# A change to a kernel

A Trainium2 kernel in raw Bass. Each change is traced through the code before it is run; then its result is given, and at the end why.

## The inputs

From the reference program:

~~~python
D_MODEL = 1024
BATCH = 1
SEQ = 2048
DEPTH = 2
CHUNK = 64
D_MIX = D_MODEL
HEAD_DIM = 64
ATT_WIDTH = D_MIX // 2
ATT_HEADS = ATT_WIDTH // HEAD_DIM
ATT_KV_HEADS = ATT_HEADS // 4
ATT_GROUP = ATT_HEADS // ATT_KV_HEADS
KV_WIDTH = ATT_KV_HEADS * HEAD_DIM
WINDOW = 128
WINDOW_CHUNKS = WINDOW // CHUNK
POOL_WIDTH = D_MIX // 4
POOL_WINDOWS = (2, 4, 8, 16)
POOL_GROUPS = len(POOL_WINDOWS)
POOL_GROUP_DIM = POOL_WIDTH // POOL_GROUPS
RET_WIDTH = D_MIX // 4
RET_HEADS = RET_WIDTH // HEAD_DIM
ROPE_BASE = 10000.0
IN_SIZES = (ATT_WIDTH, KV_WIDTH, KV_WIDTH, POOL_WIDTH, RET_WIDTH, RET_WIDTH, RET_WIDTH, RET_WIDTH)
D_IN = sum(IN_SIZES)
IN_SPLITS = [int(s) for s in np.cumsum(IN_SIZES)[:-1]]
N_EXPERTS = 32
N_EXPERT_GROUPS = 8
EXPERTS_PER_GROUP = N_EXPERTS // N_EXPERT_GROUPS
TOP_K = 2
D_EXPERT = D_MODEL // 2
EPS = 1e-6
kernel_name = "hybrid_swa_pool_retention_grouped_moe"
_drawn_inputs = setup_inputs
def setup_inputs(seed: int = 0) -> dict:
    key = jax.random.key(seed)
    ks = jax.random.split(key, 16)
    f32 = jnp.float32
    n = lambda k, shape, sc: jax.random.normal(k, shape, f32) * sc
    return {
        "x": n(ks[0], (BATCH, SEQ, D_MODEL), 1.0),
        "norm_mix": 1.0 + n(ks[1], (DEPTH, D_MODEL), 0.1),
        "w_in": n(ks[2], (DEPTH, D_MODEL, D_IN), D_MODEL ** -0.5),
        "q_norm": 1.0 + n(ks[3], (DEPTH, HEAD_DIM), 0.1),
        "k_norm": 1.0 + n(ks[4], (DEPTH, HEAD_DIM), 0.1),
        "sinks": n(ks[5], (DEPTH, ATT_HEADS), 0.5),
        "pool_w": n(ks[6], (DEPTH, POOL_GROUPS, POOL_GROUP_DIM, POOL_GROUP_DIM), POOL_GROUP_DIM ** -0.5),
        "pool_scale": 1.0 + n(ks[7], (DEPTH, POOL_WIDTH), 0.1),
        "w_out": n(ks[8], (DEPTH, D_MIX, D_MODEL), 0.5 * D_MIX ** -0.5),
        "norm_ffn": 1.0 + n(ks[9], (DEPTH, D_MODEL), 0.1),
        "router_w": n(ks[10], (D_MODEL, N_EXPERTS), D_MODEL ** -0.5),
        "router_b": n(ks[11], (N_EXPERTS,), 0.01),
        "w_gate": n(ks[12], (DEPTH, N_EXPERTS, D_MODEL, D_EXPERT), D_MODEL ** -0.5),
        "w_up": n(ks[13], (DEPTH, N_EXPERTS, D_MODEL, D_EXPERT), D_MODEL ** -0.5),
        "w_down": n(ks[14], (DEPTH, N_EXPERTS, D_EXPERT, D_MODEL), 0.5 * D_EXPERT ** -0.5),
    }
def setup_inputs(seed=0):
    import zlib
    import numpy as np
    out = dict(_drawn_inputs(seed))
    spreads = {}
    factors = {'sinks': 6.636}
    for name, (base, spread) in spreads.items():
        noise = np.random.default_rng([zlib.crc32(name.encode()), seed]).standard_normal(out[name].shape)
        drawn = base * np.exp(spread * noise) if base else spread * noise
        out[name] = __import__('jax').numpy.asarray(drawn.astype(out[name].dtype))
    for name, factor in factors.items():
        out[name] = (out[name] * factor).astype(out[name].dtype)
    return out
~~~

## The kernel

This version passes the check below. Parts that the changes do not touch are left out, as marked.

~~~python
from contextlib import ExitStack
import numpy as np
import concourse.bass as bass
from concourse import mybir
P = 128
SEQ, D, DEPTH = 2048, 1024, 2
TILES = SEQ // P
DC = D // P
DIN = 2048
HD = 64
QW, KVW, UW, RW = 512, 128, 256, 256
Q0, K0, V0 = 0, QW, QW + KVW
# ... lines 13 to 15 left out
NE, DE = 32, 512
FC = DE // P
NT = 168
WIDTHS = (NT,) * 6 + (160,) * 2 + (155,) * 2 + (150,) * 3 + (140,) * 3 + (135,) * 8 + (P,) * 8
GROUPS = tuple(-(-w // 32) for w in WIDTHS)
TURN_GROUPS = sum(GROUPS)
GATHERS = (0,) + GROUPS[1:]
LANE_GATHERS = tuple(sum(GATHERS[b::2]) for b in range(2))
REST = WIDTHS[0] - P
GMAX = max(GROUPS)
PIECE = D // 4
ROUNDS = -(-SEQ // NT)
STRIDE = ROUNDS * NT
PADS = 512
EPS = 1e-6
BIG = 1e30
# ... lines 32 to 37 left out
ALU = mybir.AluOpType
ACT = mybir.ActivationFunctionType
X = mybir.AxisListType.X
CONSTS = {}
# ... lines 42 to 49 stand in the diff
def constant_arrays():
    c = np.zeros((P, NCONST), np.float64)
    def put(name, a):
        at, n = CONSTS[name]
        c[:, at:at + n] = np.asarray(a, np.float64).reshape(P, n)
    i, j = np.arange(P)[:, None], np.arange(P)[None, :]
    put("ident", i == j)
    put("before", i < j)
    put("ones", np.ones((P, P)))
    put("causal", i <= j)
    cur, first, prev = (np.zeros((P, 4, P)) for _ in range(3))
    for n, w in enumerate(WINDOWS):
        band = (j - i >= 0) & (j - i < w)
        cur[:, n] = band / w - (i == j)
        first[:, n] = band / np.minimum(j + 1, w) - (i == j)
        prev[:, n] = (j + P - i < w) / w
    put("pool_cur", cur)
    put("pool_first", first)
    put("pool_prev", prev)
    gamma = 1.0 - 2.0 ** (-5.0 - np.arange(4))
    g = np.zeros((2, 64, 2))
    for h in range(4):
        g[h % 2, :, h // 2] = gamma[h] ** P
# ... lines 73 to 79 stand in the diff
    put("place32", np.tile(np.arange(32), (P, 1)))
# ... lines 81 to 86 stand in the diff
    ang = (np.arange(SEQ, dtype=np.float32)[:, None] * freq[None, :]).astype(np.float64)
    at = (np.arange(SEQ) % P + 1)[:, None]
    scale = np.concatenate([gamma[None] ** at, gamma[None] ** -at * HD ** -0.5], 1)
    rot = np.stack([np.cos(ang), np.sin(ang)], 1)[:, :, None, :] * scale[:, None, :, None]
    pads = np.zeros((NE * STRIDE, 2), np.int32)
    pads[:, 0] = 4 * (SEQ + np.arange(NE * STRIDE) % (PADS // 2))
    return {"consts": c.astype(np.float32), "rot": rot.reshape(SEQ, 512).astype(np.float32),
            "pads": pads}
def by_quarters(a, axis):
    n = a.ndim - axis - 1
    a = a.reshape(a.shape[:axis] + (4, DC, 32) + a.shape[axis + 1:])
    return a.swapaxes(axis + 1, axis + 2).reshape(a.shape[:axis] + (D,) + a.shape[a.ndim - n:])
def by_chunks(a):
    return a.reshape(a.shape[:-1] + (4, DC, 32)).swapaxes(-3, -2).reshape(a.shape)
def small_parameters(norm_mix, norm_ffn, q_norm, k_norm, sinks, pool_w, pool_scale, router_w, router_b):
    both = lambda a: np.concatenate([a, a], 1)[:, :, None]
    per_chunk = lambda a: a.reshape(DEPTH, -1, P).transpose(0, 2, 1)
    heads = sinks.reshape(DEPTH, 2, 2, 2).transpose(0, 2, 3, 1)
    heads = np.broadcast_to(heads[:, :, None, :, :, None], (DEPTH, 2, 64, 2, 2, 2)).reshape(DEPTH, P, 8)
    maps = np.zeros((DEPTH, 2, 64, 2, 2, 64), pool_w.dtype)
    for g in range(4):
        maps[:, g % 2, :, g // 2, g % 2] = pool_w[:, g]
    maps = maps.reshape(DEPTH, P, 2 * P)
    router = np.broadcast_to(router_w.reshape(DC, P, NE).transpose(1, 0, 2).reshape(1, P, DC * NE), (DEPTH, P, DC * NE))
# ... lines 111 to 114 left out
def program(nc, x, small, w_in, w_out, w_gate, w_up, w_down, consts_d, rot_d, pads_d, out):
    hrows = nc.dram_tensor("hrows", (SEQ + PADS, D), F32).ap()
    table = nc.dram_tensor("table", (NE * STRIDE, 2), I32).ap()
    hpieces, opieces = (t.rearrange("t (a c) -> (t a) c", a=4) for t in (hrows, out))
    with ExitStack() as ctx:
        def sb(name, cols, dt=F32):
            return ctx.enter_context(nc.sbuf_tensor(name, [P, cols], dt))
        def sem(name):
            return ctx.enter_context(nc.semaphore(name))
        bank = [ctx.enter_context(nc.psum_tensor(f"bank{i}", [P, 512], F32)) for i in range(8)]
        bA, bB, bC, bD, bE, bF, bIP0, bIP1 = bank
        bIP = [bIP0, bIP1]
        cst = sb("cst", NCONST)
        def const(name, p0=0, p1=P):
            at, n = CONSTS[name]
            return cst[p0:p1, at:at + n]
        ident, before, ones, causal = (const(n) for n in ("ident", "before", "ones", "causal"))
# ... lines 132 to 139 left out
        gmix8, gffn = par[:, 0:8], par[:, 8:16]
# ... lines 141 to 143 left out
        rw = par[:, 284:540].rearrange("p (d e) -> p d e", d=DC)
# ... lines 145 to 149 left out
        tab = sb("tab", NE * GMAX * 2, I32)[:, :].rearrange("p (i g c) -> p i g c", i=NE, g=GMAX)
        quarter = sb("quarter", GMAX, I32)
        tab0 = sb("tab0", 4, I32)[:, :].rearrange("p (k c) -> p k c", k=2)
        row0 = sb("row0", 2, I32)
        order = sb("order", 32, I32)
        stat = sb("stat", 64)
        rf = [stat[:, 62 + k:63 + k] for k in range(2)]
        newton = sb("newton", 48)
        tok = sb("tok", 2)
        arena = sb("arena", ARENA)
        used = {"mix": 0, "moe": 0}
        def part(phase, n):
            at = used[phase]
            used[phase] = at + n
            assert used[phase] <= ARENA, used
            return arena[:, at:at + n]
        xf, xq = part("mix", D), part("mix", D)
        xr = [part("mix", D) for _ in range(2)]
        xT, hT = (part("mix", D).rearrange("p (d n) -> p d n", d=DC) for _ in range(2))
# ... lines 169 to 174 stand in the diff
        rt = [part("mix", 512).rearrange("p (n h d) -> p n h d", n=2, h=8) for _ in range(2)]
        qT = part("mix", 512).rearrange("p (g c j n) -> p g c j n", g=2, c=2, j=2)
        kTr = part("mix", 512).rearrange("p (g c r n) -> p g c r n", g=2, c=2, r=2)
        rT = part("mix", 512).rearrange("p (j n) -> p j n", j=4)
        pr = part("mix", 1024).rearrange("p (a g n) -> p a g n", a=2, g=4)
        prT = part("mix", 1024).rearrange("p (a g n) -> p a g n", a=2, g=4)
        v0w = [part("mix", 128) for _ in range(2)]
        upv = [part("mix", 256) for _ in range(2)]
        iT = part("mix", 512).rearrange("p (h n) -> p h n", h=4)
        dT = part("mix", 256).rearrange("p (j n) -> p j n", j=2)
        logits4 = dT[:, 0]
        state = [part("mix", 128).rearrange("p (j e) -> p j e", j=2) for _ in range(2)]
        kv = part("mix", 128).rearrange("p (j e) -> p j e", j=2)
        ysq, z = (part("mix", 256).rearrange("p (a j e) -> p a j e", a=2, j=2) for _ in range(2))
        yc = part("mix", 256)
# ... lines 190 to 196 stand in the diff
        slotf = part("mix", 2)
        sloti = [sb(f"sloti{b}", 2, I32) for b in range(2)]
        pay = [sb(f"pay{b}", 4, I32) for b in range(2)]
        xg, ysb = ([part("moe", GMAX * PIECE) for _ in range(2)] for _ in range(2))
        xT_all = [part("moe", DC * 32 * GMAX) for _ in range(2)]
        sgm_all, hTm_all = (part("moe", FC * NT) for _ in range(2))
        rows0 = [xg[0][:, 0:D], ysb[0][0:REST, 0:D]]
        piece = part("moe", NE * GMAX).bitcast(I32).rearrange("p (i g) -> p i g", i=NE)
        consts_full, pad_rows = sem("consts_full"), sem("pad_rows")
        par_full, wout_full = sem("par_full"), sem("wout_full")
        win_full = [sem(f"win_full{n}") for n in range(4)]
        xr_full, rt_full = ([sem(f"{n}_full{b}") for b in range(2)] for n in ("xr", "rt"))
# ... lines 209 to 215 stand in the diff
        pe_rows0, xT_part = sem("pe_rows0"), sem("xT_part")
        sumsq_f, rf_ready, hT_ready = sem("sumsq_f"), sem("rf_ready"), sem("hT_ready")
        proj_psum, proj_ready = sem("proj_psum"), sem("proj_ready")
        qk_ready, rope_ready, pe_qkrT = sem("qk_ready"), sem("rope_ready"), sem("pe_qkrT")
        qkT_ready, rT_ready, pe_scores = sem("qkT_ready"), sem("rT_ready"), sem("pe_scores")
        neg_max, exp_done, probs_ready = sem("neg_max"), sem("exp_done"), sem("probs_ready")
        inner_ready, pe_h2T, h2T_ready, pe_router = sem("inner_ready"), sem("pe_h2T"), sem("h2T_ready"), sem("pe_router")
        pe_ykv, kvd_read, ysq_ready, z_ready = sem("pe_ykv"), sem("kvd_read"), sem("ysq_ready"), sem("z_ready")
        exp_gate, silu_ready, yc_ready = sem("exp_gate"), sem("silu_ready"), sem("yc_ready")
        pe_pT, pT_ready, pe_lin, pool_ready = sem("pe_pT"), sem("pT_ready"), sem("pe_lin"), sem("pool_ready")
# ... lines 226 to 232 stand in the diff
        passed = sem("passed")
        slots_free = sem("slots_free")
        rounds_ready, keys_ready, pe_order = sem("rounds_ready"), sem("keys_ready"), sem("pe_order")
        gu_done, down_done = sem("gu_done"), sem("down_done")
        x_turned, xT_ready = sem("x_turned"), sem("xT_ready")
        y_turned, y_scaled = sem("y_turned"), sem("y_scaled")
        silu_done, hid_ready = sem("silu_done"), sem("hid_ready")
        x_adds = sem("x_adds")
# ... lines 241 to 247 left out
        def xT_at(b, w):
            return xT_all[b].rearrange("p (n w) -> p n w", n=DC)[:, :, 0:w]
        def windows(tile, at, n, stride, w):
            g = -(-w // 32)
            step = w // g
            first = tile[:, at:at + 32]
# ... lines 254 to 259 stand in the diff
            e.wait_ge(s, value)
            e.sem_inc(passed, 1)
        def steps(e, run):
            run(0, 0, True, False, False)
# ... lines 264 to 273 left out
        def experts(run):
            for i in range(NE):
                run(i, i // 2, i % 2, WIDTHS[i])
# ... lines 277 to 286 left out
        def _(e):
# ... lines 288 to 290 left out
            with e.Fori(0, DEPTH) as l:
                h0 = e.snap(halves)
                def load_x(dst, full, t):
                    with e.If(l == 0):
                        e.dma_start(dst, x[rows(t), :]).then_inc(full, 16)
                    with e.Else():
                        e.dma_start(dst, out[rows(t), :]).then_inc(full, 16)
                def load_par():
                    e.dma_start(par[:, :], small[bass.ds(l, 1)].rearrange("o p n -> p (o n)")).then_inc(par_full, 16)
# ... lines 300 to 334 left out
                def step(s, b, front, back, tail):
                    t0 = l * TILES + s
                    if tail:
                        wait_alone(e, h2n_ready, t0 - 1)
# ... lines 339 to 342 left out
                    if front:
# ... lines 344 to 351 left out
                        if tail:
                            wait_alone(e, x_stored, (t0 - 1) * 16)
                            wait_alone(e, pe_h2T, t0 - 1)
                        load_x(xr[b], xr_full[b], s)
                    if front and not back:
                        rest()
                    if back:
                        wait_alone(e, x_new, t0 * 2)
                        e.dma_start(out[rows(s - 1), :], xr[1 - b]).then_inc(x_stored, 16)
                def load_weights(i, b, n=None):
                    for g in range(2):
                        for k, w in enumerate((w_gate, w_up)):
                            src = w[bass.ds(l, 1), bass.ds(i, 1), :, :].rearrange("o u (p d) f -> p (o u d) f", d=DC)
                            e.dma_start(wexp[:, b, g, k * 2048:(k + 1) * 2048].rearrange("p (d f) -> p d f", d=4),
                                        src[:, 4 * g:4 * g + 4, :]).then_inc(w_full[g][b], 16)
                    if n is not None:
                        wait_alone(e, down_done, n + 1)
                    for k in range(2):
                        src = w_down[bass.ds(l, 1), bass.ds(i, 1), k * 256:(k + 1) * 256, :]
# ... lines 371 to 376 stand in the diff
                wait_alone(e, slots_written, (l + 1) * TILES * 32)
                load_table0(0)
                R = read_rounds(e, l)
                with e.Fori(0, R) as r:
                    h = e.snap(halves)
# ... lines 382 to 404 stand in the diff
            e.wait_ge(x_stored, DEPTH * TILES * 16)
            e.wait_ge(h_stored, DEPTH * TILES * 16)
            e.wait_ge(table_clear, DEPTH * 16)
            e.wait_ge(pad_rows, PADS // P * 32)
        @block.gpsimd
        def _(e):
# ... lines 411 to 417 left out
            e.memset(tab, 0)
            e.memset(tab0, 0)
            e.tensor_copy(quarter[:, :], const("quarter"))
            e.drain()
            e.tensor_copy(tab[:, :, :, 0], const("spare").unsqueeze(1).to_broadcast([P, NE, GMAX]))
# ... lines 423 to 427 left out
            with e.Fori(0, DEPTH) as l:
                def step(s, b, front, back, tail):
# ... lines 430 to 436 left out
                    if front:
# ... lines 438 to 454 left out
                        if back:
# ... lines 456 to 462 left out
                    if tail:
                        wait_alone(e, slots_ready, t0 - 1)
                        for k in range(2):
                            e.indirect_dma_start(
                                table, bass.IndirectOffsetOnAxis(ap=sloti[b][:, k:k + 1].bitcast(U32), axis=0),
# ... lines 468 to 472 left out
                wait_alone(e, h_stored, (l + 1) * TILES * 16)
                wait_alone(e, x_stored, (l + 1) * TILES * 16)
                e.wait_ge(pad_rows, PADS // P * 32)
# ... lines 476 to 481 stand in the diff
                        e.drain()
                        for k, n in enumerate((P, REST)):
                            e.indirect_dma_start(rows0[k], None, hrows, bass.IndirectOffsetOnAxis(
                                ap=row0[0:n, k:k + 1].bitcast(U32), axis=0)).then_inc(rows0_in[k], 16)
# ... lines 486 to 503 stand in the diff
                                ap=piece[:, i, g:g + 1].bitcast(U32), axis=0), ysb[b][:, g * PIECE:(g + 1) * PIECE], None,
                                compute_op=ALU.add).then_inc(added, 16)
                        wait_alone(e, added, (turn * TURN_GROUPS + groups_to(i + 1)) * 16)
                        e.nop().then_inc(x_adds, 1)
                    def expert(i, half, b, w):
                        gather(i, b, w)
                        if i >= 2:
                            add(i - 2, b, WIDTHS[i - 2])
                    experts(expert)
                    for i in (NE - 2, NE - 1):
                        add(i, i % 2, WIDTHS[i])
                    e.reg_add(halves, halves, NE // 2)
                    e.reg_add(turns, turns, 1)
        @block.scalar
        def _(e):
# ... lines 519 to 523 left out
            with e.Fori(0, DEPTH) as l:
                e.wait_ge(par_full, (l + 1) * 16)
                def sumsq_front(s, b):
                    e.wait_ge(xf_full, (l * TILES + s + 1) * 16)
                    a(squares, xf, ACT.Square, accum_out=stat[:, 0:1]).then_inc(sumsq_f, 1)
                sumsq_front(0, 0)
                def step(s, b, front, back, tail):
                    t0 = l * TILES + s
                    o = 1 - b
                    if back:
                        e.wait_ge(pe_qkrT, t0)
                        for g in range(2):
                            a(qT[:, g].rearrange("p c j n -> p j c n"),
                              bC[:, 256 * g:256 * g + 256].rearrange("p (j c n) -> p j c n", j=2, c=2), ACT.Copy, scale=qgs[:, 0:1])
                        a(kTr[:, :, :, o], bD[:, 0:256].rearrange("p (g c n) -> p g c n", g=2, c=2), ACT.Copy,
# ... lines 539 to 541 left out
                    if front:
# ... lines 543 to 547 left out
                        a(proj[b][:, 0:512], bIP0[:, :], ACT.Copy, scale=rf[b]).then_inc(proj_ready, 1)
                    if back:
                        e.wait_ge(neg_max, t0)
                        for k in range(2):
                            for g in range(4):
                                n = 4 * k + g
                                a(pr[:, k, g], (bC, bD)[k][:, g * P:(g + 1) * P], ACT.Exp, bias=stat[:, 16 + n:17 + n],
                                  scale=1.0, accum_out=stat[:, 24 + n:25 + n])
                        a(stat[:, 40:48], stat[:, 32:40], ACT.Exp).then_inc(exp_done, 1)
                    if front:
# ... lines 558 to 566 stand in the diff
                        e.wait_ge(pe_ykv, t0)
                        for k in range(2):
                            a(ysq[:, k], (bE, bF)[k][:, 256:384].rearrange("p (h e) -> p h e", h=2), ACT.Square)
                        e.drain().then_inc(ysq_ready, 1)
                    if front:
                        e.wait_ge(proj_psum, t0 * 4 + 3)
                        a(proj[b][:, 1024:1536], bIP0[:, :], ACT.Copy, scale=rf[b]).then_inc(proj_ready, 1)
                    if back:
                        e.wait_ge(pe_pT, t0)
                        for k in range(2):
                            a(prT[:, k].rearrange("p g n -> p (g n)"), (bC, bD)[k][:, :], ACT.Copy)
                        e.drain().then_inc(pT_ready, 1)
                        e.wait_ge(pe_lin, t0)
                        for j in range(2):
                            a(mixT[:, 4 + j], bB[:, j * P:(j + 1) * P], ACT.Copy, scale=pscale[:, j:j + 1])
                        e.drain().then_inc(pool_ready, 1)
                    if front:
                        e.wait_ge(proj_psum, t0 * 4 + 4)
                        a(proj[b][:, 1536:2048], bIP1[:, :], ACT.Copy, scale=rf[b]).then_inc(proj_ready, 1)
                    if back:
                        e.wait_ge(pe_pv, t0)
                        a(mixT[:, 0:4].rearrange("p j n -> p (j n)"), bF[:, :], ACT.Copy).then_inc(attn_ready, 1)
                        e.wait_ge(x_new, t0 * 2)
                        a(squares, xr[o], ACT.Square, accum_out=stat[:, 4:5]).then_inc(sumsq_2, 1)
                steps(e, step)
                R = read_rounds(e, l)
                with e.Fori(0, R):
                    h = e.snap(halves)
                    turn = e.snap(turns)
                    w0 = WIDTHS[0]
                    e.wait_ge(pe_rows0, turn + 1)
                    for d in range(4, DC):
                        a(xT_at(0, w0)[:, d, 0:P], bB[:, (d - 4) * P:(d - 3) * P], ACT.Copy, scale=gffn8[:, d:d + 1])
                    e.drain().then_inc(xT_part, 1)
                    def y_scale(i, b):
                        e.wait_ge(y_turned, h * 2 + i + 2)
                        for g in range(GROUPS[i]):
                            y = ysb[b][:, g * PIECE:(g + 1) * PIECE]
                            a(y, y, ACT.Copy, scale=tab[:, i, g, 1:2].bitcast(F32)).then_inc(y_scaled, 1)
                    def expert(i, half, b, w):
                        n = h * 2 + i
                        sgm = at_width(sgm_all, w)
# ... lines 609 to 616 left out
                    y_scale(NE - 1, 1)
                    e.reg_add(halves, halves, NE // 2)
                    e.reg_add(turns, turns, 1)
        @block.vector
        def _(e):
# ... lines 622 to 631 left out
            def rstd(dst, src, n):
                w = dst.shape[1]
                val, y, t = newton[:, 0:w], newton[:, 16:16 + w], newton[:, 32:32 + w]
                v.tensor_scalar(val, src, 1.0 / n, EPS, ALU.mult, ALU.add)
# ... lines 636 to 638 left out
                v.tensor_scalar(y.bitcast(I32), t.bitcast(I32), -1.0, float(0x5f3759df), ALU.mult, ALU.add)
                e.drain()
                for k in range(3):
# ... lines 642 to 645 left out
                    v.scalar_tensor_tensor(out=dst if k == 2 else y, in0=t, scalar=1.5, in1=y, op0=ALU.add, op1=ALU.mult)
                    e.drain()
            def bc(ap, shape):
                return ap.to_broadcast(shape)
            def norm_front(l, s, b):
                e.wait_ge(sumsq_f, l * TILES + s + 1)
                rstd(rf[b], stat[:, 0:1], D)
                e.nop().then_inc(rf_ready, 1)
# ... lines 654 to 659 stand in the diff
                e.drain()
                def xT_of(s):
                    e.wait_ge(xq_full, (l * TILES + s + 1) * 64)
                    v.transpose(xT.rearrange("p d (g n) -> p g d n", g=4), xq)
                    e.drain().then_inc(xq_turned, 1)
                def hT_of(s):
                    v.tensor_tensor(hT, xT, bc(gmix8.unsqueeze(2), [P, DC, P]), ALU.mult).then_inc(hT_ready, 1)
                e.wait_ge(x_adds, e.snap(halves) * 2 + 1)
                xT_of(0)
                hT_of(0)
                norm_front(l, 0, 0)
                def norm_2(s, o):
# ... lines 672 to 678 stand in the diff
                        e.wait_ge(h_stored, (t0 - 1) * 16)
                    v.tensor_scalar(h2n, xr[o], stat[:, 5:6], None, ALU.mult).then_inc(h2n_ready, 1)
                def step(s, b, front, back, tail):
                    t0 = l * TILES + s
                    o = 1 - b
                    if back:
                        e.wait_ge(pe_qkrT, t0)
                        v.tensor_copy(rT.rearrange("p j n -> p (j n)"), bE[:, :]).then_inc(rT_ready, 1)
                    if back:
                        e.wait_ge(pe_scores, t0)
                        for k in range(2):
                            v.tensor_tensor(iT.rearrange("p (j a) n -> p a j n", a=2)[:, k],
                                            (bE, bF)[k][:, 0:256].rearrange("p (j n) -> p j n", j=2),
                                            bc(causal.unsqueeze(1), [P, 2, P]), ALU.mult)
# ... lines 693 to 697 left out
                        for k in range(2):
                            v.tensor_reduce(stat[:, 8 + 4 * k:12 + 4 * k], (bC, bD)[k][:, :].rearrange("p (g n) -> p g n", g=4),
                                            X, ALU.max)
                        e.drain()
                        v.tensor_tensor(stat[:, 8:16], stat[:, 8:16], sink, ALU.max)
                        e.drain()
                        v.tensor_scalar(stat[:, 16:24], stat[:, 8:16], -1.0, None, ALU.mult)
                        v.tensor_tensor(stat[:, 32:40], sink, stat[:, 8:16], ALU.subtract)
# ... lines 706 to 714 stand in the diff
                    if back:
                        e.wait_ge(exp_gate, t0)
                        v.tensor_scalar(eg, eg, 1.0, None, ALU.add)
                        e.drain()
# ... lines 719 to 722 left out
                        v.tensor_tensor(stat[:, 24:32], stat[:, 24:32], stat[:, 40:48], ALU.add)
                        e.drain()
                        v.reciprocal(stat[:, 24:32], stat[:, 24:32])
                        e.drain()
                        v.tensor_tensor(pr.rearrange("p a g n -> p (a g) n"), pr.rearrange("p a g n -> p (a g) n"),
                                        bc(stat[:, 24:32].unsqueeze(2), [P, 8, P]), ALU.mult).then_inc(probs_ready, 1)
                    if front and has_next(s):
                        norm_front(l, s + 1, o)
                        xT_of(s + 1)
                    if back:
                        e.wait_ge(pe_ykv, t0)
                        v.tensor_tensor(kv, bB[:, 0:128].rearrange("p (j e) -> p j e", j=2), state[o], ALU.add)
                        v.tensor_copy(dT, bB[:, 256:512].rearrange("p (j n) -> p j n", j=2))
                        e.drain().then_inc(kvd_read, 1)
                        v.tensor_tensor(state[b], kv, bc(const("gamma").unsqueeze(2), [P, 2, HD]), ALU.mult)
# ... lines 738 to 767 left out
                    if back:
                        for k in range(2):
# ... lines 770 to 773 left out
                            v.tensor_tensor(xr[o][:, cols], xr[o][:, cols], bIP[k][:, :], ALU.add).then_inc(x_new, 1)
                            if k == 0 and front and has_next(s):
# ... lines 776 to 778 left out
                        if front:
# ... lines 780 to 782 left out
                def first_of(vals, width, top, hot, rev):
                    v.tensor_reduce(top, vals, X, ALU.max)
                    e.drain()
                    v.scalar_tensor_tensor(out=r32[:, 0:width], in0=vals, scalar=top, in1=rev, op0=ALU.is_equal, op1=ALU.mult)
                    e.drain()
                    v.tensor_reduce(top, r32[:, 0:width], X, ALU.max)
                    e.drain()
                    v.tensor_scalar(hot, rev, top, None, ALU.is_equal)
                    e.drain()
                def route(l, s, b):
                    e.wait_ge(exp_router, l * TILES + s - 1)
                    v.tensor_scalar(es, es, 1.0, None, ALU.add)
                    e.drain()
                    v.reciprocal(sc, es)
# ... lines 797 to 825 stand in the diff
                    e.drain()
                    v.tensor_tensor(stat[:, 3:4], stat[:, 6:7], stat[:, 7:8], ALU.add)
                    e.drain()
                    v.reciprocal(stat[:, 3:4], stat[:, 3:4])
                    e.drain()
                def place(l, s, b):
                    t0 = l * TILES + s
                    e.wait_ge(slots_free, t0 - 1)
                    v.tensor_scalar(pay[b][:, :].bitcast(F32).rearrange("p (k c) -> p k c", k=2)[:, :, 1], stat[:, 6:8],
# ... lines 835 to 841 stand in the diff
                    v.tensor_tensor(base[:, :], bE[:, 416:448], base[:, :], ALU.add)
                    v.tensor_tensor_reduce(junk, oh1, slots, 1.0, 0.0, ALU.mult, ALU.add, slotf[:, 0:1])
                    e.drain()
# ... lines 845 to 850 stand in the diff
                v.tensor_tensor(base[:, :], base[:, :], const("slot0"), ALU.subtract)
                e.drain()
                v.scalar_tensor_tensor(out=keys[:, :], in0=base[:, :], scalar=32.0, in1=const("keys"), op0=ALU.mult, op1=ALU.add)
                e.drain()
                v.tensor_tensor_reduce(junk, keys[:, :], ident[:, 0:32], 1.0, 0.0, ALU.mult, ALU.add, ranks[:, 0:1])
                e.drain()
                v.tensor_scalar(junk, keys[:, :], ranks[:, 0:1], None, ALU.is_gt)
                e.drain()
                v.tensor_reduce(ranks[:, 1:2], junk, X, ALU.add)
                e.drain()
                for k, what in enumerate((ranks[:, 0:1], const("token"))):
                    v.scalar_tensor_tensor(out=hot_keys[:, 32 * k:32 * k + 32], in0=const("place32"), scalar=ranks[:, 1:2],
                                           in1=bc(what, [P, 32]), op0=ALU.is_equal, op1=ALU.mult)
                e.drain().then_inc(keys_ready, 1)
                e.wait_ge(pe_order, l + 1)
                v.tensor_copy(order[:, :], bB[:, 32:64])
                v.tensor_scalar(junk, bB[:, 0:32], 1.0 / 32, None, ALU.mult)
                e.drain()
                v.tensor_tensor(junk, junk, const("per_width"), ALU.mult)
                e.drain()
                v.tensor_tensor(junk, junk, const("offset"), ALU.subtract)
                e.drain()
                v.tensor_reduce(count[:, 0:1], junk, X, ALU.max)
                e.drain()
                v.tensor_scalar(junk[:, 0:ROUNDS], const("thr"), count[:, 0:1], None, ALU.is_lt)
# ... lines 876 to 880 left out
                with e.Fori(0, R):
                    h = e.snap(halves)
                    turn = e.snap(turns)
                    def x_in(i, n, b, w):
                        xT = xT_at(b, w)
                        e.wait_ge(gathered[b], (turn * LANE_GATHERS[b] + lane_gathers_to(i)) * 16)
# ... lines 887 to 894 left out
                        v.tensor_tensor(xT, xT, bc(gffn8.unsqueeze(2), [P, DC, w]), ALU.mult).then_inc(xT_ready, 1)
# ... lines 896 to 906 left out
                    e.wait_ge(pe_rows0, turn + 1)
                    v.tensor_tensor(xT0[:, 0:4, 0:P], bA[:, :].rearrange("p (d n) -> p d n", d=4),
                                    bc(gffn8[:, 0:4].unsqueeze(2), [P, 4, P]), ALU.mult)
                    v.tensor_tensor(xT0[:, :, P:], bF[:, 0:DC * REST].rearrange("p (d n) -> p d n", d=DC),
                                    bc(gffn8.unsqueeze(2), [P, DC, REST]), ALU.mult).then_inc(xT_ready, 1)
# ... lines 912 to 931 left out
        def _(e):
# ... lines 933 to 940 left out
            with e.Fori(0, DEPTH) as l:
                e.wait_ge(y_turned, e.snap(halves) * 2 + 1)
                e.wait_ge(par_full, (l + 1) * 16)
                def step(s, b, front, back, tail):
# ... lines 945 to 964 left out
                    def rank(t0):
                        e.wait_ge(picks_ready, t0 - 1)
                        mm(bE[:, 384:416], before, pick, start=True, stop=True)
                        mm(bE[:, 416:448], ones, pick, start=True, stop=True).then_inc(pe_rank, 1)
# ... lines 969 to 987 left out
                    if back:
                        e.wait_ge(qkT_ready, t0)
                        for g in range(2):
                            for c in range(2):
                                for a in range(2):
# ... lines 993 to 996 left out
                                    if c == 0:
                                        f = kTr[ph, g].rearrange("p c r n -> p (c r) n")
                                        keys = f[:, o:4 - o:3 - 2 * o]
                                    else:
                                        keys = kTr[ph, g, :, o]
                                    mm(dst[:, at:at + P].rearrange("p (c n) -> p c n", c=2), q, keys, start=True, stop=True)
# ... lines 1003 to 1015 left out
                    if tail:
                        e.wait_ge(x_new, (t0 - 1) * 2)
                        for d in range(DC):
                            i = tr((bA, bB)[d // 4][:, (d % 4) * P:(d % 4) * P + P], xr[b][:, d * P:(d + 1) * P])
                        i.then_inc(pe_h2T, 1)
# ... lines 1021 to 1026 stand in the diff
                    chunk(2, (0, 4))
                    if tail:
                        e.wait_ge(parts_read, t0 - 1)
                        mm(bA[:, 256:288], logits4, const("fold"), start=True, stop=True).then_inc(pe_router, 1)
                    if back:
                        u = proj[o][:, U0:U0 + UW]
                        rv = proj[o][:, RV0:RV0 + RW]
                        for h in range(4):
                            ph = slice(64 * (h % 2), 64 * (h % 2) + 64)
                            mm(bB[ph, 64 * (h // 2):64 * (h // 2) + 64], rk[:, 256 + 64 * h:320 + 64 * h],
                               rv[:, 64 * h:64 * h + 64], start=True, stop=True)
                        for j in range(2):
                            for last in ((False,) if first else (False, True)):
                                for g in (2 * j, 2 * j + 1):
                                    ph = slice(64 * (g % 2), 64 * (g % 2) + 64)
                                    dst = bB[ph, 256 + P * j:256 + P * j + P]
# ... lines 1043 to 1105 left out
                mm(bB[:, 0:64], ones, hot_keys[:, :], start=True, stop=True).then_inc(pe_order, 1)
# ... lines 1107 to 1109 left out
                with e.Fori(0, R):
                    h = e.snap(halves)
                    turn = e.snap(turns)
                    e.wait_ge(y_turned, h * 2 + 1)
                    for k, n in enumerate((P, REST)):
                        wait_alone(e, rows0_in[k], turn * 16 + 16)
# ... lines 1116 to 1126 left out
                    def expert(i, half, b, w):
# ... lines 1128 to 1130 left out
                        if i == 0:
                            wait_alone(e, xT_part, turn + 1)
# ... lines 1133 to 1165 left out
    arrays.update((name, by_quarters(inputs[name], 2)) for name in ("w_gate", "w_up"))
# ... lines 1167 to 1175 left out
~~~

## The check

Each version is built for the chip and then run in the instruction-level simulator with its race detector on. The run must end, and the outputs must be finite and agree with the reference within bounds. A version can fail by a data race, a semaphore race, a deadlock, NaN or inf, wrong values, a read of memory that it has not written, or a refusal by the build. The simulator fills memory that was never written with NaN and refuses most reads of bytes that still belong to an earlier tile. The race detector takes semaphore waits and drains, with what follows from them, as order. Queue order serves between TensorE's matmuls and transposes, except in the row-tile case below; on another engine it does not order a compute instruction's write after an earlier compute instruction's read, whatever the distance. It also counts as data races, when nothing orders them, two engines on one PSUM bank and 32-partition quadrant, reads included; two matmuls from different row tiles of one tiling mode into one bank and quadrant; and two Pool instructions in which different Q7 cores both read or both write the same 16 partitions, the cores being counted from each operand's start partition. A wait on an engine's compute instruction covers its earlier compute instructions. Most reads of SBUF or PSUM bytes last written under another tensor's name are refused, padding included.

## Change 1, to the kernel above

~~~diff
--- before.py
+++ after.py
@@ -42,8 +42,8 @@
 _at = 0
 for _name, _n in (("ident", P), ("before", P), ("ones", P), ("causal", P), ("pool_cur", 4 * P),
                   ("pool_first", 4 * P), ("pool_prev", 4 * P), ("gamma", 2), ("fold", 32), ("rev8", 8),
-                  ("rev32", 32), ("slot0", 32), ("thr", ROUNDS), ("token", 1), ("keys", 32), ("place32", 32),
-                  ("per_width", 32), ("offset", 32), ("quarter", GMAX), ("spare", GMAX)):
+                  ("slot0", 32), ("thr", ROUNDS), ("token", 1), ("keys", 32), ("place32", 32),
+                  ("per_width", 32), ("offset", 32), ("quarter", GMAX), ("spare", GMAX), ("ahead", 16)):
     CONSTS[_name] = (_at, _n)
     _at += _n
 NCONST = _at
@@ -73,7 +73,6 @@
     put("fold", i % 32 == np.arange(32)[None, :])
     put("gamma", g)
     put("rev8", np.tile(8 - np.arange(8), (P, 1)))
-    put("rev32", np.tile(32 - np.arange(32), (P, 1)))
     put("slot0", np.tile(STRIDE * np.arange(NE), (P, 1)))
     put("thr", np.tile(np.arange(ROUNDS), (P, 1)))
     put("keys", np.tile(32 - np.arange(32) + FIRST * 32 * (np.arange(32) == 0), (P, 1)))
@@ -81,6 +80,7 @@
     put("per_width", np.tile(1.0 / np.array(WIDTHS), (P, 1)))
     put("offset", np.tile((1.015 + FIRST * (np.arange(32) == 0)) / np.array(WIDTHS), (P, 1)))
     put("token", i)
+    put("ahead", np.tile((np.arange(4)[None, :] < np.arange(4)[:, None]).reshape(1, 16), (P, 1)))
     put("quarter", np.tile(i // 32, (1, GMAX)))
     put("spare", 4 * (SEQ + PADS // 2 + 32 * np.arange(GMAX)[None, :] + i % 32))
     freq = (1.0 / (10000.0 ** (np.arange(32) / 32.0)).astype(np.float32)).astype(np.float32)
@@ -169,6 +169,7 @@
         proj = [part("mix", DIN) for _ in range(2)]
         h2n, h2T = part("mix", D), part("mix", D).rearrange("p (d n) -> p d n", d=DC)
         sq, qn, kn = part("mix", 640), part("mix", 512), part("mix", 256)
+        rivals = sq[:, 0:256].rearrange("p (g j k) -> p g j k", g=8, j=4)
         keys, hot_keys, ranks, count = sq[:, 0:32], sq[:, 32:96], sq[:, 96:98], sq[:, 98:102]
         rk = part("mix", 512)
         rtmp = part("mix", 1024).rearrange("p (n h d) -> p n h d", n=4, h=8)
@@ -190,7 +191,7 @@
         squares = part("mix", 512).bitcast(mybir.dt.bfloat16)
         eg, sg = part("mix", 256), part("mix", 256)
         mixT = part("mix", D).rearrange("p (d n) -> p d n", d=DC)
-        es, sc, bi, mb, mb2 = (part("mix", 32) for _ in range(5))
+        es, sc, bi, losses = (part("mix", 32) for _ in range(4))
         r32, oh1, oh2, pick, slots, junk = (part("mix", 32) for _ in range(6))
         g2, g2n = part("mix", 16).rearrange("p (g k) -> p g k", g=8), part("mix", 16).rearrange("p (g k) -> p g k", g=8)
         g8 = [part("mix", 8) for _ in range(6)]
@@ -209,7 +210,7 @@
         xf_full, xq_full, xq_turned = sem("xf_full"), sem("xq_full"), sem("xq_turned")
         x_stored, h_stored, table_clear = sem("x_stored"), sem("h_stored"), sem("table_clear")
         w_full = [[sem(f"w_full{g}{b}") for b in range(2)] for g in range(3)]
-        tab_full = [sem(f"tab_full{b}") for b in range(2)]
+        tab_full = [sem(f"tab_full{j}") for j in range(4)]
         slots_written, added = sem("slots_written"), sem("added")
         gathered = [sem(f"gathered{b}") for b in range(2)]
         tab0_in, tabq_in, rows0_in = sem("tab0_in"), sem("tabq_in"), [sem(f"rows0_in{k}") for k in range(2)]
@@ -226,7 +227,7 @@
         pe_ycT, ycT_ready, pe_pv, attn_ready = sem("pe_ycT"), sem("ycT_ready"), sem("pe_pv"), sem("attn_ready")
         vw_ready = sem("vw_ready")
         pe_oproj, x_new = sem("pe_oproj"), sem("x_new")
-        pe_parts, sumsq_2, h2n_ready = sem("pe_parts"), sem("sumsq_2"), sem("h2n_ready")
+        pe_parts, h2T_half, r2_ready, sumsq_2, h2n_ready = sem("pe_parts"), sem("h2T_half"), sem("r2_ready"), sem("sumsq_2"), sem("h2n_ready")
         parts_read, exp_router, picks_ready, pe_rank = sem("parts_read"), sem("exp_router"), sem("picks_ready"), sem("pe_rank")
         rank_read = sem("rank_read")
         slots_ready = sem("slots_ready")
@@ -254,6 +255,8 @@
             return bass.AP(first.tensor, first.offset, [first.ap[0], [stride, n], [step, g], [1, 32]])
         def groups_to(i):
             return sum(GROUPS[:i])
+        def tables_to(i):
+            return sum(1 for k in range(1, i + 1) if k % 4 == i % 4)
         def lane_gathers_to(i):
             return sum(GATHERS[i % 2:i + 1:2])
         def wait_alone(e, s, value):
@@ -371,6 +374,11 @@
                         e.dma_start(wexp[:, b, 2, k * 2048:(k + 1) * 2048].rearrange("p (f c) -> p f c", f=2),
                                     src.rearrange("o u (f p) c -> p (o u f) c", p=P)).then_inc(w_full[2][b], 16)
                 steps(e, step)
+                def load_table(i, slot, full):
+                    w, g = WIDTHS[i], GROUPS[i]
+                    for a in range(4):
+                        e.dma_start(tab[32 * a:32 * a + w // g, i, 0:g, :], table[bass.ds(slot, w), :].rearrange(
+                            "(g s) c -> s g c", g=g)).then_inc(full, 16)
                 def load_table0(slot):
                     e.dma_start(tab0[:, 0], table[bass.ds(slot, P), :]).then_inc(tab0_in, 16)
                     e.dma_start(tab0[0:REST, 1], table[bass.ds(slot + P, REST), :]).then_inc(tab0_in, 16)
@@ -382,23 +390,22 @@
                     wait_alone(e, x_adds, h * 2 + 1)
                     def expert(i, half, b, w):
                         n = h * 2 + i
-                        index = i if i == 0 else e.value_load(order[0:1, i:i + 1], min_val=0, max_val=NE - 1)
-                        slot = e.snap(index * STRIDE + r * w)
+                        slot = e.snap(r * w)
                         wait_alone(e, gu_done, n * 2 + 2)
-                        g = GROUPS[i]
                         if i == 0:
                             with e.If(r > 0):
                                 load_table0(slot)
-                        for a in range(4):
-                            e.dma_start(tab[32 * a:32 * a + w // g, i, 0:g, :], table[bass.ds(slot, w), :].rearrange(
-                                "(g s) c -> s g c", g=g)).then_inc(tab_full[b] if i else tabq_in, 16)
+                        if i < NE - 1:
+                            following = e.value_load(order[0:1, i + 1:i + 2], min_val=0, max_val=NE - 1)
+                            load_table(i + 1, e.snap(following * STRIDE + r * WIDTHS[i + 1]), tab_full[(i + 1) % 4])
                         if i == 0:
+                            load_table(0, slot, tabq_in)
                             with e.If(r > 0):
                                 wait_alone(e, down_done, n + 1)
                                 load_weights(i, b)
                             wait_alone(e, x_turned, h * 2 + 1)
                         else:
-                            load_weights(index, b, n)
+                            load_weights(e.value_load(order[0:1, i:i + 1], min_val=0, max_val=NE - 1), b, n)
                     experts(expert)
                     e.reg_add(halves, halves, NE // 2)
             wait_alone(e, x_adds, e.snap(halves) * 2 + 1)
@@ -476,6 +483,9 @@
                 with e.Fori(0, R):
                     h = e.snap(halves)
                     turn = e.snap(turns)
+                    def pieces(i):
+                        e.tensor_tensor(piece[:, i, 0:GROUPS[i]], tab[:, i, 0:GROUPS[i], 0], quarter[:, 0:GROUPS[i]], ALU.add)
+                        e.drain()
                     def gather_rows(turn):
                         wait_alone(e, tab0_in, turn * 32 + 32)
                         e.tensor_scalar(row0[:, :], tab0[:, :, 0], 0.25, None, ALU.mult)
@@ -486,18 +496,18 @@
                     def gather(i, b, w):
                         if i == 0:
                             gather_rows(turn)
-                        if i == 0:
-                            wait_alone(e, tabq_in, turn * 64 + 64)
-                        else:
-                            wait_alone(e, tab_full[b], turn * (NE // 2 - 1 + b) * 64 + (i // 2 + b) * 64)
-                        e.tensor_tensor(piece[:, i, 0:GROUPS[i]], tab[:, i, 0:GROUPS[i], 0], quarter[:, 0:GROUPS[i]], ALU.add)
-                        e.drain()
+                            return
+                        wait_alone(e, tab_full[i % 4], (turn * tables_to(NE - 4 + i % 4) + tables_to(i)) * 64)
+                        pieces(i)
                         if i >= 2:
                             wait_alone(e, x_turned, h * 2 + i - 1)
                         for g in range(GATHERS[i]):
                             e.indirect_dma_start(xg[b][:, g * PIECE:(g + 1) * PIECE], None, hpieces, bass.IndirectOffsetOnAxis(
                                 ap=piece[:, i, g:g + 1].bitcast(U32), axis=0)).then_inc(gathered[b], 16)
                     def add(i, b, w):
+                        if i == 0:
+                            wait_alone(e, tabq_in, turn * 64 + 64)
+                            pieces(0)
                         for g in range(GROUPS[i]):
                             wait_alone(e, y_scaled, turn * TURN_GROUPS + groups_to(i) + g + 1)
                             e.indirect_dma_start(opieces, bass.IndirectOffsetOnAxis(
@@ -558,9 +568,12 @@
                         e.wait_ge(proj_psum, t0 * 4 + 2)
                         a(proj[b][:, 512:1024], bIP1[:, :], ACT.Copy, scale=rf[b]).then_inc(proj_ready, 1)
                     if tail:
+                        if not (front or back):
+                            e.wait_ge(pe_h2T, t0 - 1)
+                            a(h2T[:, 4:8], bB[:, :].rearrange("p (d n) -> p d n", d=4), ACT.Copy).then_inc(h2T_half, 1)
                         e.wait_ge(pe_parts, t0 - 1)
                         a(logits4, bA[:, 0:P], ACT.Copy).then_inc(parts_read, 1)
-                        e.wait_ge(h2n_ready, t0 - 1)
+                        e.wait_ge(r2_ready, t0 - 1)
                         e.wait_ge(pe_router, t0 - 1)
                         a(es, bA[:, 256:288], ACT.Exp, scale=stat[:, 1:2]).then_inc(exp_router, 1)
                     if back:
@@ -654,6 +667,7 @@
             e.wait_ge(consts_full, 16)
             with e.Fori(0, DEPTH) as l:
                 e.wait_ge(par_full, (l + 1) * 16)
+                v.tensor_tensor(rw, rw, bc(gffn.unsqueeze(2), [P, DC, NE]), ALU.mult)
                 v.tensor_scalar(qgs[:, :], qg, HD ** -0.5, None, ALU.mult)
                 v.tensor_copy(base[:, :], const("slot0"))
                 v.memset(state[0], 0.0)
@@ -672,7 +686,7 @@
                     t0 = l * TILES + s
                     e.wait_ge(sumsq_2, t0)
                     rstd(stat[:, 5:6], stat[:, 4:5], D)
-                    v.tensor_scalar(stat[:, 1:2], stat[:, 5:6], -1.0, None, ALU.mult)
+                    v.tensor_scalar(stat[:, 1:2], stat[:, 5:6], -1.0, None, ALU.mult).then_inc(r2_ready, 1)
                     if isinstance(s, int) and s == 1:
                         e.wait_ge(pad_rows, PADS // P * 32)
                     else:
@@ -706,9 +720,8 @@
                         e.drain().then_inc(neg_max, 1)
                     if tail:
                         e.wait_ge(pe_h2T, t0 - 1)
-                        for k in range(2):
-                            v.tensor_tensor(h2T[:, 4 * k:4 * k + 4], (bA, bB)[k][:, :].rearrange("p (d n) -> p d n", d=4),
-                                            bc(gffn[:, 4 * k:4 * k + 4].unsqueeze(2), [P, 4, P]), ALU.mult)
+                        for k in range(2 if front or back else 1):
+                            v.tensor_copy(h2T[:, 4 * k:4 * k + 4], (bA, bB)[k][:, :].rearrange("p (d n) -> p d n", d=4))
                         e.drain().then_inc(h2T_ready, 1)
                         if not (front or back):
                             norm_2(TILES, 1 - TILES % 2)
@@ -797,29 +810,34 @@
                     e.drain()
                     v.tensor_tensor(bi, sc, rb, ALU.add)
                     e.drain()
+                    of4 = bi.rearrange("p (g k) -> p g k", g=8)
+                    other, own = bc(of4.unsqueeze(2), [P, 8, 4, 4]), bc(of4.unsqueeze(3), [P, 8, 4, 4])
                     b4 = bi.rearrange("p (g k j) -> p g k j", g=8, k=2)
                     v.tensor_tensor(g2, b4[:, :, :, 0], b4[:, :, :, 1], ALU.max)
                     v.tensor_tensor(g2n, b4[:, :, :, 0], b4[:, :, :, 1], ALU.min)
+                    v.tensor_tensor(rivals[:, :, :, 4:8], other, own, ALU.is_equal)
                     e.drain()
                     v.tensor_tensor(g8[0], g2[:, :, 0], g2[:, :, 1], ALU.max)
                     v.tensor_tensor(g8[1], g2[:, :, 0], g2[:, :, 1], ALU.min)
                     v.tensor_tensor(g8[2], g2n[:, :, 0], g2n[:, :, 1], ALU.max)
+                    v.tensor_tensor(rivals[:, :, :, 0:4], other, own, ALU.is_gt)
                     e.drain()
                     v.tensor_tensor(g8[1], g8[1], g8[2], ALU.max)
+                    v.tensor_tensor(rivals[:, :, :, 4:8], rivals[:, :, :, 4:8],
+                                    bc(const("ahead").rearrange("p (j k) -> p j k", j=4).unsqueeze(1), [P, 8, 4, 4]), ALU.mult)
                     e.drain()
                     v.tensor_tensor(g8[0], g8[0], g8[1], ALU.add)
+                    v.tensor_reduce(losses, rivals.rearrange("p g j k -> p (g j) k"), X, ALU.add)
                     e.drain()
                     first_of(g8[0], 8, stat[:, 2:3], g8[3], const("rev8"))
-                    v.tensor_scalar(g8[4], g8[3], 1.0, BIG, ALU.subtract, ALU.mult)
-                    e.drain()
-                    v.tensor_tensor(mb.rearrange("p (g k) -> p g k", g=8), bi.rearrange("p (g k) -> p g k", g=8),
-                                    bc(g8[4].unsqueeze(2), [P, 8, 4]), ALU.add)
-                    e.drain()
-                    first_of(mb, 32, stat[:, 2:3], oh1, const("rev32"))
-                    v.scalar_tensor_tensor(out=mb2, in0=oh1, scalar=-BIG, in1=mb, op0=ALU.mult, op1=ALU.add)
-                    e.drain()
-                    first_of(mb2, 32, stat[:, 2:3], oh2, const("rev32"))
-                    v.tensor_tensor(pick, oh1, oh2, ALU.add).then_inc(picks_ready, 1)
+                    hot = bc(g8[3].unsqueeze(2), [P, 8, 4])
+                    by_group = lambda t: t.rearrange("p (g k) -> p g k", g=8)
+                    v.scalar_tensor_tensor(out=by_group(pick), in0=by_group(losses), scalar=2.0, in1=hot,
+                                           op0=ALU.is_lt, op1=ALU.mult).then_inc(picks_ready, 1)
+                    for k, oh in enumerate((oh1, oh2)):
+                        v.scalar_tensor_tensor(out=by_group(oh), in0=by_group(losses), scalar=float(k), in1=hot,
+                                               op0=ALU.is_equal, op1=ALU.mult)
+                    e.drain()
                     v.tensor_tensor_reduce(junk, oh1, sc, 1.0, 0.0, ALU.mult, ALU.add, stat[:, 6:7])
                     e.drain()
                     v.tensor_tensor_reduce(junk, oh2, sc, 1.0, 0.0, ALU.mult, ALU.add, stat[:, 7:8])
@@ -835,7 +853,6 @@
                                     stat[:, 3:4], None, ALU.mult)
                     v.tensor_copy(pay[b][:, :].rearrange("p (k c) -> p k c", k=2)[:, :, 0], tok[:, :])
                     e.drain()
-                    v.tensor_scalar(tok[:, :], tok[:, :], float(4 * P), None, ALU.add)
                     e.wait_ge(pe_rank, t0 - 1)
                     v.tensor_tensor(slots, bE[:, 384:416], base[:, :], ALU.add)
                     e.drain()
@@ -845,6 +862,7 @@
                     v.tensor_tensor_reduce(junk, oh2, slots, 1.0, 0.0, ALU.mult, ALU.add, slotf[:, 1:2])
                     e.drain().then_inc(rank_read, 1)
                     v.tensor_copy(sloti[b][:, :], slotf).then_inc(slots_ready, 1)
+                    v.tensor_scalar(tok[:, :], tok[:, :], float(4 * P), None, ALU.add)
                 v.tensor_scalar(tok[:, :], bc(const("token"), [P, 2]), 4.0, None, ALU.mult)
                 e.drain()
                 steps(e, step)
@@ -1021,6 +1039,8 @@
                     chunk(1)
                     if tail:
                         e.wait_ge(h2T_ready, t0 - 1)
+                        if not (front or back):
+                            e.wait_ge(h2T_half, l + 1)
                         for d in range(DC):
                             i = mm(bA[32 * (d % 4):32 * (d % 4) + 32, 0:P], rw[:, d], h2T[:, d], start=(d < 4), stop=(d >= 4))
                         i.then_inc(pe_parts, 1)
~~~

### Trace

1. Hunks in order.
- CONSTS drops `rev32` and adds `ahead` (16 columns); `put` follows.
- `rivals` is a view of `sq[:, 0:256]`.
- `mb`, `mb2` give way to `losses`.
- `tab_full` becomes four semaphores, and `tables_to` is new.
- `h2T_half` and `r2_ready` are new.
- Sync loads table i+1 during expert i. Table 0 is loaded after table 1, on `tabq_in`.
- Pool moves the `tabq_in` wait and the `piece` computation of expert 0 from `gather(0)` to `add(0)`.
- ACT copies `bB` into `h2T[:, 4:8]` in the last tail step, and waits `r2_ready` in place of `h2n_ready`.
- Vector folds `gffn` into `rw`, copies `h2T` plain, selects the experts by counting losses, and moves the `tok` increment.
- PE waits `h2T_half` in the last tail.

2. Constants. `ahead` is `(k < j)` of shape 4x4, reshaped to (1,16) and tiled to (P,16), so `put` accepts it. `rearrange("p (j k)")` gives 1 where k comes before j. `rev32` has no printed reader left. The arena loses one 32-column part.

3. Does the new selection give the same picks? `own` varies with j and `other` with k. `rivals[..., 0:4]` is other > own, and `[..., 4:8]` is equality times `ahead`. The sum over 8 is the number of rivals in the group that beat j, ties going to the lower index. Losses 0 and 1 are the first and second pick. `losses < 2` times the group's hot flag gives `pick`, and equality with 0 and 1 gives `oh1` and `oh2`. The old code took the lowest index on ties too. Every operand has three free dimensions, and g and j merge, since 4*8 = 32 is the stride of g. A drain stands between each write and its reader, and the `e.drain()` after the loop precedes the reads of `oh1`. The values hold.

4. `rivals` shares `sq` with `keys` and `hot_keys`. Those are written after all steps and read by PE, and Vector then waits `pe_order`. `ranks` and `count`, also in `sq`, are used after the steps too; the other users of `sq` are in lines left out, so nothing is claimed from them.

5. `rw` is multiplied in place after `par_full`, before the `e.drain()` that closes the prologue. PE reads `rw` only after `h2T_ready`, a Vector increment well past that drain. Each layer reloads `par`, so the factor enters once per layer. `rw[:, d]` times `gffn[:, d]` is the factor that `h2T` used to carry, so the logits agree up to rounding.

6. Last tail, l=0: s=17, t0=17. ACT waits `pe_h2T` >= 16, reads `bB`, writes `h2T[:, 4:8]` and increments `h2T_half` to 1. Vector copies only k=0, from `bA`. PE waits `h2T_ready` >= 16 and `h2T_half` >= 1 before its matmuls into `bA`. The two readers use different banks. The earlier PE reads of `h2T` are covered by `pe_h2T`, since a wait covers that engine's earlier instructions. At l=1 the value is 2, matching `l + 1`. No cycle in the printed lines: the printed wait ahead of `pe_h2T` is on `x_new`, which came earlier.

7. `r2_ready`: `norm_2` increments it on the write of `stat[:, 1:2]`, once per tile. At t0=17 ACT needs 16, and Vector's `norm_2(TILES, ...)` in the same step supplies the 16th without needing ACT's exp. The next write of `stat[:, 1:2]` waits for `sumsq_2`, which ACT gives after its exp. Dropping `h2n_ready` leaves no printed ACT access unguarded, because ACT does not touch `h2n`.

8. `tok`: the increment now follows `slots_ready`. The copy that reads `tok` is separated from it by drains, and the next `place` comes after the drains in `route`. Closed.

9. Counts of `tab_full`. Class 1 holds 1, 5, ..., 29 (8 tables); classes 2 and 3 hold 8 each; class 0 holds 4, ..., 28 (7). `tables_to(NE - 4 + i % 4)` gives tables_to(29)=8, tables_to(30)=8, tables_to(31)=8 and tables_to(28)=7. Each load makes 4*16 = 64. Turn 0: gather(1) waits 64, gather(5) waits 128, gather(31) waits 512. Turn 1: gather(1) waits (8+1)*64 = 576. All match.

10. Can two loads of one class overlap an unfinished wait? Table i+1 goes out after the `gu_done` wait of iteration i, so an expert about two back has consumed its rows. The previous load of that class is table i-3, which Pool has waited for by then. At a turn's start `x_adds` covers all earlier adds. The old contents of `tab[:, i+1]` are released by that same wait.

11. Expert 0 has a different path. Who reads `tab[:, 0]`? Pool's `pieces(0)` reads column 0, now after `wait_alone(e, tabq_in, turn * 64 + 64)` in `add(0)`. ACT reads column 1: `a(y, y, ACT.Copy, scale=tab[:, i, g, 1:2].bitcast(F32))` in `y_scale(0, 0)`. Its only printed wait is `e.wait_ge(y_turned, h * 2 + i + 2)`. What puts that read after the four DMAs on `tabq_in`?

12. Follow `y_turned` back for expert 0. The outputs come from PE, fed by `rows0`, which Pool gathers after `tab0_in`, not `tabq_in`, and by the expert weights on `w_full`. None of these waits for `tabq_in`. On the sync queue `load_table(0, slot, tabq_in)` is issued before `load_weights(1)`, but expert 0's outputs do not wait for those weights, and the Trainium skill's DMA page says completion is not FIFO per issuing engine, so issue order alone does not show that table 0 has landed.

13. How was it ordered before? Pool waited `tabq_in` inside `gather(0)`, ahead of every `gather(1)` DMA. Only `y_scale(NE - 1, 1)` follows ACT's expert loop, so the call inside expert i is for i-1, and `y_scale(0)` falls in ACT's expert 1. Work of expert 1 needs `gathered[1]`, hence Pool past `tabq_in`. The exact place in lines 609 to 616 is left out.

14. Now `gather(0)` returns after `gather_rows`, and `gather(1)` waits only `tab_full[1]`. Pool's `tabq_in` wait sits in `add(0, ...)`, called in expert 2 after `gather(2)`. `add(0)` then waits `y_scaled`, which ACT gives after the read in question. So the wait helps the second reader and not the first. Even if ACT's expert 1 depends on gathers 1 and 2, both are issued before the `tabq_in` wait. Only gather(3) and later follow it, and ACT cannot need those for expert 1. The DMA write of `tab[:, 0, :, 1]` and the ACT read are therefore unordered by any printed wait, in the first turn already.

15. Could another engine supply the order? Sync never waits `tabq_in`. The unchanged hidden lines of PE, Vector and ACT could help by waiting on it themselves, and the previous version gave them no need to. The timing is probably benign, since table 0 is small, but the detector goes by semaphores.

16. `value_load` of `order[0:1, i+1]` stays in range through i+1 = 31, because the guard is `i < NE - 1`. `pieces(0)` rewrites `piece[:, 0]` only after the last turn's adds were waited. Neither adds a fault.

17. Weighing: values, counts and deadlocks close. The open fault is the weight column of table 0, read by ACT while its DMA is ordered only against Pool's later add. It holds on every schedule and is met in the first MoE turn. The forecast is a data race between the sync DMA into `tab[:, 0]` and ACT's scale read. The remaining doubt is a hidden wait on `tabq_in`.

Verdict before the run: it fails with a data race (chance of passing: 15 in 100).

### Result

The version failed with a data race.

~~~text
RaceCondition: Single-core race (core 0)
READ(tab) without proper synchronization with prior op WRITE(tab) that updates tabq_in to 16, but this READ only waited on tabq_in >= 0. The prior op is SDMA packets on HWDGE queue of SP (qSPDynamicHW) engines 0,1,2,3,4,5,6,7,8,9,10,11,12,13 (#172 on engine 0).
Prior Instruction I-703 :  SP DMACopy out=[dt.int32@tab_set:[[384, 28], [2, 6], [1, 2]], R64[SP_bcreg0_lo:SP_bcreg0_hi]] in=[dt.int32@table_set:R[SP_tmp_701][[2, 28], [56, 6], [1, 2]], R64[SP_bcreg0_lo:SP_bcreg0_hi]] queue=qSPDynamicHW mode=Copy oob_is_err=True cce_op=AluOpType.bypass single_packet=False ant_dge_precooked=True  update:S[tabq_in]+=16
Current Instruction I-5504 : ACT Activation wait:S[y_turned]>=R[Activation_tmp_5501] out=[dt.float32@arena_set+3072:[[25016, 128], [1, 256]]] in=[dt.float32@arena_set+3072:[[25016, 128], [1, 256]], 0, dt.float32@tab_set+1:[[384, 128], [1, 1]], 0] func=ActivationFunctionType.Copy  update:S[y_scaled]++1
~~~

## Trying a fix

Steps 11 and 14 found it: the activation reading `tab_set+1` waits only `y_turned`, while the SP write updates `tabq_in`, counted as 0 there. ACT must wait for all four loads, 64 per turn; Pool's deferred wait can stay in `add(0)`.

~~~diff
--- before.py
+++ after.py
@@ -613,4 +613,6 @@
                     e.drain().then_inc(xT_part, 1)
                     def y_scale(i, b):
+                        if i == 0:
+                            e.wait_ge(tabq_in, turn * 64 + 64)
                         e.wait_ge(y_turned, h * 2 + i + 2)
                         for g in range(GROUPS[i]):
~~~

The wait counts every increment of the four loads before ACT reads table 0's weights. The next turn's loads follow `x_adds`, hence Pool's `add(0)`, `y_scaled` and this wait, so their increments are safe. Sync issues table 0 before expert 1's weights and needs no scaled rows for it, so no cycle appears. Later tables reach ACT through their gathers. What remains is a fault in later turns or layer 1 that this race hid; a pass is likely. Chance of passing: 86 in 100.

The patched version passed the check.

The pass confirms the order in the simulator; the patched version was not run on a chip. It is a cure: ACT waits for data it reads, and Pool's deferral stays. Restoring the wait in `gather(0)` would likely also serve, undoing that deferral; it was not run. "needs no scaled rows for it" holds within a turn; `x_adds` makes Sync need the previous turn's. "through their gathers" rests partly on left-out lines. No run tested other hunks alone.

## Why change 1 failed

The Trainium skill's DMA page gives the deciding rule: only the full completion count says that all data has landed, and completion is not FIFO per issuing engine. In the starting kernel Pool waited for that count in `gather(0)`, ahead of expert 1's gathers; ACT's read was likely ordered through them. A chip is exposed too, to zero or earlier weights. A wrong value there is possible rather than certain; it was not run on a chip.

The trace in hindsight. Steps 11 to 14 decided it, and the message confirms their pair of accesses. Step 3 says "Every operand has three free dimensions"; `by_group(losses)`, `by_group(pick)` and `hot` are [P, 8, 4], with two free dimensions, and `g8` tiles have one. The pick logic is unaffected. Step 4 has PE read both `keys` and `hot_keys`; the printed matmul that increments `pe_order` reads only `hot_keys`, and Vector reads `keys`. The counts of step 9 recount correctly. Step 10 rested on how `gu_done` is counted, and step 13 on where ACT calls `y_scale(0, 0)`; both are left out. The result settles the doubt of step 17: no hidden wait on `tabq_in` covers ACT. The patched version's pass supports the conclusions of steps 3 and 5 to 10 in the simulator.

To carry over. When a wait on a DMA's semaphore is moved later on one engine, list every engine that reads any column of the loaded tile, and check that each still reaches that full count before its read, directly or through a chain.
